# A change to a kernel

A Trainium2 kernel in Tile. Each change is traced through the code before it is run; then its result is given, and at the end why.

## The inputs

From the reference program:

~~~python
D_MODEL = 2048
BATCH = 1
SEQ = 1024
DEPTH = 1
DEC_BATCH = 8
DEC_SEQ = 16
PAST_LEN = 1024
CHUNK = 64
Q_BLOCK = 128
D_MIX = D_MODEL
D_POOL = D_MIX // 2
POOL_WINDOWS = (2, 4, 8, 16)
N_POOL_GROUPS = len(POOL_WINDOWS)
POOL_GROUP = D_POOL // N_POOL_GROUPS
POOL_HIST = max(POOL_WINDOWS) - 1
N_HEADS = 8
D_NOPE = 128
D_ROPE = 64
D_V = 128
D_MLA = N_HEADS * D_V
Q_RANK = D_MODEL // 4
KV_RANK = D_MODEL // 8
D_PLE = 256
ROPE_THETA = 10000.0
EPS = 1e-6
ATTN_SCALE = (D_NOPE + D_ROPE) ** -0.5
NEG_INF = -1e30
D_IN = 2 * D_POOL + Q_RANK + KV_RANK + D_ROPE + D_MLA
SPLIT_IDX = (D_POOL, 2 * D_POOL, 2 * D_POOL + Q_RANK, 2 * D_POOL + Q_RANK + KV_RANK,
             2 * D_POOL + Q_RANK + KV_RANK + D_ROPE)
kernel_name = 'hymba_pool_mla_streaming_step'
_drawn_inputs = setup_inputs
def setup_inputs(seed: int = 0) -> dict:
    key = jax.random.key(seed)
    ks = jax.random.split(key, 32)
    f32 = jnp.float32
    def nrm(k, shape, scale=1.0):
        return jax.random.normal(k, shape, f32) * scale
    def gain(k, n):
        return 1.0 + 0.1 * jax.random.normal(k, (DEPTH, n), f32)
    return {
        'x_prompt': nrm(ks[0], (BATCH, SEQ, D_MODEL)),
        'x_sample': nrm(ks[1], (DEC_BATCH, DEC_SEQ, D_MODEL)),
        'cache_ckv': nrm(ks[2], (DEPTH, DEC_BATCH, PAST_LEN, KV_RANK)),
        'cache_krope': nrm(ks[3], (DEPTH, DEC_BATCH, PAST_LEN, D_ROPE)),
        'state_pool': nrm(ks[4], (DEPTH, DEC_BATCH, POOL_HIST, D_POOL)),
        'p_prompt': nrm(ks[5], (DEPTH, BATCH, SEQ, D_PLE)),
        'p_sample': nrm(ks[6], (DEPTH, DEC_BATCH, DEC_SEQ, D_PLE)),
        'norm_g': gain(ks[7], D_MODEL),
        'w_in': nrm(ks[8], (DEPTH, D_MODEL, D_IN), D_MODEL ** -0.5),
        'q_norm_g': gain(ks[9], Q_RANK),
        'w_uq': nrm(ks[10], (DEPTH, Q_RANK, N_HEADS * (D_NOPE + D_ROPE)), Q_RANK ** -0.5),
        'kv_norm_g': gain(ks[11], KV_RANK),
        'w_ukv': nrm(ks[12], (DEPTH, KV_RANK, N_HEADS * (D_NOPE + D_V)), KV_RANK ** -0.5),
        'q_nope_g': gain(ks[13], D_NOPE),
        'q_rope_g': gain(ks[14], D_ROPE),
        'k_nope_g': gain(ks[15], D_NOPE),
        'k_rope_g': gain(ks[16], D_ROPE),
        'w_pool': nrm(ks[17], (DEPTH, N_POOL_GROUPS, POOL_GROUP, POOL_GROUP), POOL_GROUP ** -0.5),
        'pool_scale': gain(ks[18], D_POOL),
        'w_out': nrm(ks[19], (DEPTH, D_MIX, D_MODEL), D_MIX ** -0.5),
        'ple_norm_g': gain(ks[20], D_MODEL),
        'w_ple_gate': nrm(ks[21], (DEPTH, D_MODEL, D_MODEL), D_MODEL ** -0.5),
        'b_ple_gate': nrm(ks[22], (DEPTH, D_MODEL), 0.01),
        'w_ple': nrm(ks[23], (DEPTH, D_PLE, D_MODEL), D_PLE ** -0.5),
    }
def setup_inputs(seed=0):
    import zlib
    import numpy as np
    out = dict(_drawn_inputs(seed))
    spreads = {}
    factors = {'cache_ckv': 3.057,
     'cache_krope': 5.722,
     'q_norm_g': 8.0,
     'q_nope_g': 8.0,
     'q_rope_g': 8.0,
     'k_nope_g': 8.0,
     'ple_norm_g': 3.262,
     'b_ple_gate': 53.412}
    for name, (base, spread) in spreads.items():
        noise = np.random.default_rng([zlib.crc32(name.encode()), seed]).standard_normal(out[name].shape)
        drawn = base * np.exp(spread * noise) if base else spread * noise
        out[name] = __import__('jax').numpy.asarray(drawn.astype(out[name].dtype))
    for name, factor in factors.items():
        out[name] = (out[name] * factor).astype(out[name].dtype)
    return out
~~~

## The kernel

This version passes the check below. Parts that the changes do not touch are left out, as marked.

~~~python
from contextlib import ExitStack
import concourse.bass as bass
from concourse import mybir
F32 = mybir.dt.float32
F32R = mybir.dt.float32r
I32 = mybir.dt.int32
AF = mybir.ActivationFunctionType
ALU = mybir.AluOpType
AX = mybir.AxisListType
PSUM = bass.MemoryType.PSUM
DRAM = bass.MemoryType.DRAM
D = 2048
SEQ = 1024
NB = 8
NS = 16
NTOK = SEQ + NB * NS
P = 128
# ... lines 18 to 23 stand in the diff
DR = 64
QR = 512
KVR = 256
EPS = 1e-6
SCALE = (DN + DR) ** -0.5
NEG = -1e30
RSQRT_SEED = 1597463007.0
WKC = 4
GAINS = (("norm_g", KT), ("ple_norm_g", KT), ("q_norm_g", 4), ("kv_norm_g", 2), ("b_ple_gate", KT), ("pool_scale", 8),
         ("q_nope_g", 1), ("k_nope_g", 1))
class K:
    def __init__(self, tc, io):
        self.tc, self.nc, self.io = tc, tc.nc, io
        self.n = 0
        self.queue = []
    def later(self, gen):
        if next(gen, self) is not self:
            self.queue.append(gen)
    def tick(self):
        self.queue = [g for g in self.queue if next(g, self) is not self]
    def name(self, s):
        self.n += 1
        return f"{s}_{self.n}"
    def t(self, pool, shape, tag, dt=F32, **kw):
        return pool.tile(shape, dt, tag=tag, name=self.name(tag), **kw)
    def split(self, hi, lo, src, scale=None, eng=None):
        nc = self.nc
        eng = eng or nc.vector
        if scale is None:
            nc.scalar.activation(hi, src, AF.Copy)
            eng.tensor_tensor(lo, src, hi, ALU.subtract)
        else:
            nc.scalar.activation(hi, src, AF.Copy, scale=scale)
            eng.scalar_tensor_tensor(lo, src, scale, hi, ALU.mult, ALU.subtract)
    def mm3(self, out, sh, sl, mh, ml, start, stop):
        mm = self.nc.tensor.matmul
        mm(out, sh, mh, start=start, stop=False)
        mm(out, sl, mh, start=False, stop=False)
        self.last = mm(out, sh, ml, start=False, stop=stop)
    def rsqrt(self, pool, y, v, tag):
        ve = self.nc.vector
        shape = list(y.shape)
        a = self.t(pool, shape, tag + "a")
        ve.tensor_scalar(y.bitcast(I32), v.bitcast(I32), -0.5, RSQRT_SEED, ALU.mult, ALU.add)
        for _ in range(3):
            ve.tensor_tensor(a[:], y, y, ALU.mult)
            ve.scalar_tensor_tensor(a[:], a[:], -0.5, v, ALU.mult, ALU.mult)
            ve.scalar_tensor_tensor(y, a[:], 1.5, y, ALU.add, ALU.mult)
    def spread(self, pool, ps, out, r):
        nc = self.nc
        n = r.shape[1]
        rb = self.t(pool, [P, n, P], "sq")
        nc.vector.tensor_copy(rb[:], r[:].unsqueeze(2).to_broadcast([P, n, P]))
        for j in range(n):
            nc.tensor.transpose(ps[:, j * P:(j + 1) * P], rb[:, j, :], self.ident[:])
        nc.scalar.activation(out[:], ps[:, :n * P], AF.Copy)
def load_w(k, wp, src, chunks=range(KT // WKC), scales=None, bufs=5):
    nc = k.nc
    out = {}
    for c in chunks:
        raw = k.t(wp, [P, WKC, P], "wraw", bufs=3)
        nc.sync.dma_start(raw[:], src[:, c * WKC:(c + 1) * WKC, :])
        hi = k.t(wp, [P, WKC, P], "wh", F32R, bufs=bufs)
        lo = k.t(wp, [P, WKC, P], "wl", F32R, bufs=bufs)
        if scales is None:
            k.split(hi[:], lo[:], raw[:])
        else:
            for j in range(WKC):
                kt = c * WKC + j
                k.split(hi[:, j, :], lo[:, j, :], raw[:, j, :], scales[:, kt:kt + 1])
        out[c] = (hi, lo)
    return out
def project(k, ps, w, xh, xl, kts=range(KT)):
    for i, kt in enumerate(kts):
        hi, lo = w[kt // WKC]
        j = kt % WKC
        k.mm3(ps, hi[:, j, :], lo[:, j, :], xh[:, i, :], xl[:, i, :], i == 0, i == len(kts) - 1)
def phase1(k, sc):
    tc, nc, io = k.tc, k.nc, k.io
    es, left = ExitStack(), ExitStack()
    ap = [left.enter_context(tc.tile_pool(name="p1a", bufs=1, reuse_waits="tile")),
          es.enter_context(tc.tile_pool(name="p1b", bufs=1, side="right", reuse_waits="tile"))]
    wp = es.enter_context(tc.tile_pool(name="p1w", bufs=1, side="right", reuse_waits="tile"))
    rp = es.enter_context(tc.tile_pool(name="p1r", bufs=1, side="right", reuse_waits="tile"))
    mp = es.enter_context(tc.tile_pool(name="p1m", bufs=1, space=PSUM, reuse_waits="tile"))
    xh, xl = zip(*[[k.t(ap[t > 0], [P, KT, TB], f"A{t}{x}", F32R) for x in "hl"] for t in range(NT)])
    R = [k.t(rp, [P, TB], f"R{t}") for t in range(NT)]
# ... lines 111 to 116 left out
    def weights(kind, ct):
        if kind != "kr":
            return load_w(k, wp, io["w_in"][ct])
        out = []
        for c in range(KT // WKC):
            raw = k.t(wp, [P, WKC, DR], "wraw", bufs=3)
            nc.sync.dma_start(raw[:], io["w_kr"][:, c * WKC:(c + 1) * WKC, :])
            hl = k.t(wp, [P, WKC, P], "wh", F32R, bufs=5)
            k.split(hl[:, :, :DR], hl[:, :, DR:], raw[:])
            out.append(hl)
        return out
    k.ones = k.t(k.cp, [P, P], "ones")
# ... lines 129 to 131 left out
    with tc.tile_pool(name="p1x", bufs=1, side="right", reuse_waits="tile") as xp:
# ... lines 133 to 144 left out
    def row_factor(xp, t, j):
        part, v, r = stats[t]
# ... lines 147 to 177 left out
    def gated(pool, kind, n, t, w):
        ps = mm_bank()
        project(k, ps[:, :TB], w, xh[t], xl[t])
        k.tick()
        ev = k.t(pool, [P, TB], "ev", bufs=3)
# ... lines 183 to 185 left out
    with tc.tile_pool(name="p1c", bufs=1, side="right", reuse_waits="tile") as lp:
# ... lines 187 to 189 left out
        acc = {}
        for i, (kind, ct) in enumerate(cts[:7]):
            w, wn = (w0 if i == 0 else wn), weights(*cts[i + 1])
            for t in range(NT):
# ... lines 194 to 206 left out
                first = ct in (20, 16)
                last = ct in (21, 19)
                n = ct - (20 if kind == "ckv" else 16)
                ev = k.t(lp, [P, TB], "ev", bufs=3)
# ... lines 211 to 215 left out
                else:
                    sq = k.t(lp, [P, TB], "sq")
# ... lines 218 to 221 left out
        for i in range(2):
            w, wn = wn, weights(*cts[8 + i])
            for t in range(NT):
                gated(lp, "gp", i, t, w)
    with tc.tile_pool(name="p1p", bufs=1, side="right", reuse_waits="tile") as pp:
# ... lines 227 to 229 left out
        late = None
        for i, (kind, ct) in enumerate(cts[9:]):
            w, wn = wn, weights(*(cts[10 + i] if 10 + i < len(cts) else ("gm", 22)))
            for t in range(NT):
# ... lines 234 to 238 left out
                if late:
                    pool.mix(*late)
                    late = None
# ... lines 242 to 244 left out
                late = (ct // 2, t) if ct % 2 else None
        w, wn = wn, weights("gm", 23)
# ... lines 247 to 250 left out
    gp = es.enter_context(tc.tile_pool(name="p1g", bufs=1, side="right", reuse_waits="tile"))
    for i in range(1, 8):
        w, wn = wn, weights("gm", 23 + i) if i < 7 else None
# ... lines 254 to 261 left out
    nc, io = k.nc, k.io
# ... lines 263 to 275 left out
def rope_key(k, lp, aux_bank, ps, R, kc, ks, t, sc):
# ... lines 277 to 284 left out
    hl = k.t(lp, [P, 3, P], "krhl")
# ... lines 286 to 297 left out
    sl = slice(3 * t, 3 * t + 3)
# ... lines 299 to 309 left out
class Pool:
    def __init__(self, k, pp, aux_bank, inv, sc):
        self.k, self.pp, self.aux, self.inv, self.sc = k, pp, aux_bank, inv, sc
        self.d = {}
        self.prev = None
    def weights(self, g):
        k, pp = self.k, self.pp
        raw = k.t(pp, [P, 2, 256], "pwraw")
        k.nc.sync.dma_start(raw[:], k.io["w_pool"][g])
        self.wh = k.t(pp, [P, 2, 256], "pwh", F32R)
        self.wl = k.t(pp, [P, 2, 256], "pwl", F32R)
        k.split(self.wh[:], self.wl[:], raw[:])
    def window(self, u, n, out, w, lead=()):
        k, pp, nc = self.k, self.pp, self.k.nc
        L = n + HIST
        shape = [P] + list(lead) + [L]
# ... lines 326 to 337 left out
    def tile(self, ct, t, ps, R):
        k, pp, nc, io, sc = self.k, self.pp, self.k.nc, self.k.io, self.sc
        g, c2 = divmod(ct, 2)
        w = 2 << g
        d = k.t(pp, [P, TB], f"d{c2}", bufs=3 if c2 == 0 else 1)
        self.d[c2, t] = d
        n = TB if t < NT - 1 else SEQ - TB * (NT - 1)
        u = k.t(pp, [P, HIST + n], "u", bufs=2)
        if t == 0:
            nc.gpsimd.memset(u[:, :HIST], 0.0)
        else:
            nc.gpsimd.tensor_copy(u[:, :HIST], self.prev[:, TB:TB + HIST])
        self.prev = u
        nc.vector.tensor_tensor(u[:, HIST:], ps[:, :n], R[:, :n], ALU.mult)
        s = self.window(u[:], n, d[:, :n], w)
        if t == 0:
            m = w - 1
            x = k.t(pp, [P, 16], "head")
            nc.vector.tensor_tensor(x[:, :m], s[:, HIST:HIST + m], self.inv[:, :m], ALU.mult)
            nc.vector.tensor_tensor(d[:, :m], x[:, :m], u[:, HIST:HIST + m], ALU.subtract)
        if t == NT - 1:
            nc.sync.dma_start(io["npool"][ct][:, 0, :], u[:, n:n + HIST])
            us = k.t(pp, [P, NB, HIST + NS], "us")
            nc.sync.dma_start(us[:, :, :HIST], io["state_pool"][ct])
            nc.vector.tensor_tensor(us[:, :, HIST:], ps[:, n:TB].rearrange("p (b s) -> p b s", b=NB),
                                    R[:, n:].rearrange("p (b s) -> p b s", b=NB), ALU.mult)
            self.window(us[:], NS, d[:, n:].rearrange("p (b s) -> p b s", b=NB), w, (NB,))
            nc.sync.dma_start(io["npool"][ct][:, 1:, :], us[:, :, NS:])
    def mix(self, g, t):
        k, pp, nc, sc = self.k, self.pp, self.k.nc, self.sc
        hl = []
# ... lines 369 to 373 left out
        for o in range(2):
            n = 2 * g + o
            gate = k.t(pp, [P, TB], "ev", bufs=3)
            nc.sync.dma_start(gate[:], sc["gp"][t][:, n, :])
            ps = self.aux()
            sl = slice(o * P, (o + 1) * P)
# ... lines 380 to 384 left out
    nc, io, cp = k.nc, k.io, k.cp
# ... lines 386 to 392 left out
    k.ident = k.t(cp, [P, P], "ident")
class Embed:
    def __init__(self, k, es, sc, banks, bufs=2):
        self.k, self.sc, self.banks, self.bufs = k, sc, banks, bufs
        self.at = None
        self.pl = es.enter_context(k.tc.tile_pool(name="p5a", bufs=1, side="right", reuse_waits="tile"))
        self.pp = es.enter_context(k.tc.tile_pool(name="p5p", bufs=1, space=PSUM, reuse_waits="tile"))
    def block(self, t, cts=range(KT), bank=None):
        k, nc, io, pl = self.k, self.k.nc, self.k.io, self.pl
        if t != self.at:
            self.at = t
            self.ph = k.t(pl, [P, 2, TB], "h", F32R)
            self.pl_ = k.t(pl, [P, 2, TB], "l", F32R)
            for c in range(2):
                raw = k.t(pl, [P, TB], "raw")
                nc.scalar.dma_start(raw[:], io["pT"][t][:, c, :])
                k.split(self.ph[:, c, :], self.pl_[:, c, :], raw[:])
        for ct in cts:
            raw = k.t(pl, [P, 2, P], "wraw", bufs=4)
            nc.scalar.dma_start(raw[:], io["w_ple"][ct])
            wh = k.t(pl, [P, 2, P], "wh", F32R, bufs=self.bufs)
            wl = k.t(pl, [P, 2, P], "wl", F32R, bufs=self.bufs)
            k.split(wh[:], wl[:], raw[:])
            ps = bank() if bank and ct % 3 else k.t(self.pp, [P, 512], "p", bufs=self.banks)
            for c in range(2):
                k.mm3(ps[:, :TB], wh[:, c, :], wl[:, c, :], self.ph[:, c, :], self.pl_[:, c, :], c == 0, c == 1)
            ev = k.t(pl, [P, TB], "ev", bufs=2)
            nc.vector.tensor_copy(ev[:], ps[:, :TB])
            nc.scalar.dma_start(self.sc["ple"][t][:, ct, :], ev[:])
class Shared:
    def __init__(self, k):
        self.left = ExitStack()
        pl = self.left.enter_context(k.tc.tile_pool(name="mid", bufs=1, reuse_waits="tile"))
        self.wkh = k.t(pl, [P, 2, H * DN], "wkh", F32R)
        self.wkl = k.t(pl, [P, 2, H * DN], "wkl", F32R)
    def late(self, k, es):
        pr = es.enter_context(k.tc.tile_pool(name="midr", bufs=1, side="right", reuse_waits="tile"))
# ... lines 430 to 436 left out
def phase2(k, sc, sh, fill):
    tc, nc, io = k.tc, k.nc, k.io
    NQ = H * NS
    es = ExitStack()
    pl = es.enter_context(tc.tile_pool(name="p2a", bufs=1, reuse_waits="tile"))
    def bank(tag):
        return k.t(pp, [P, 512], tag, bufs=5 if tag == "pb" else 2)
    def raw_w(shape, src):
        raw = k.t(pl, shape, "raw", bufs=2)
        nc.sync.dma_start(raw[:], src)
        return raw
    def latent(nm, j, n, g, sfx="", bufs=2):
        t, cols = blk(j)
        pool = pl if nm == "ckv" and not sfx else pq
        raw = k.t(pool, [P, n, P], "raw" + nm + sfx, bufs=bufs if nm == "ckv" else 1)
# ... lines 452 to 456 left out
        hi = k.t(pool, [P, n, P], nm + "h" + sfx, F32R, bufs=bufs)
        lo = k.t(pool, [P, n, P], nm + "l" + sfx, F32R, bufs=bufs)
# ... lines 459 to 464 left out
    def load_kv(c):
        sl = slice((c % 2) * 512, (c % 2 + 1) * 512)
# ... lines 467 to 475 left out
    def inv_norms(*xs):
        v = k.t(pw, [P, len(xs), H], f"v{len(xs)}", bufs=2)
        r = k.t(pw, [P, len(xs), H], f"r{len(xs)}", bufs=2)
        for i, x in enumerate(xs):
            dim = x.shape[2]
            sq = k.t(pw, [P, H, dim], "sq")
# ... lines 482 to 494 left out
    def keys(j):
        ch, cl, _ = ckv[j]
        kn = k.t(pw, [P, H, DN], "kn")
        vv = k.t(pw, [P, H, DN], "vv")
        for c in range(4):
            ps = bank("pb")
            w = (wk, wv)[c // 2]
            sl = slice((c % 2) * 512, (c % 2 + 1) * 512)
# ... lines 503 to 505 left out
            src = ps[:].rearrange("p (h d) -> p h d", h=4)
# ... lines 507 to 522 left out
    def queries(j):
        ch, cl, _ = cq[j]
# ... lines 525 to 557 left out
    def hl(tag, shape, src):
        hi, lo = k.t(pw, shape, tag + "h", F32R), k.t(pw, shape, tag + "l", F32R)
        k.split(hi[:], lo[:], src)
        return hi, lo
    def latent_queries(g, q):
        w = hl("sw", [P, 4, KVR], raw_w([P, 4, KVR], io["w_kT"][:, 4 * g:4 * g + 4, :])[:])
        for rt in range(2):
            ps = k.t(pp, [P, 4, P], "pb", bufs=5)
            rs = slice(rt * P, (rt + 1) * P)
# ... lines 567 to 571 left out
    def own_keys(c8):
# ... lines 573 to 585 left out
        for c in range(2):
            ps = bank("pb")
            sl = slice(c * 512, (c + 1) * 512)
            for rt in range(2):
                k.mm3(ps[:], ch[:, rt, :], cl[:, rt, :], wk[0][:, rt, sl], wk[1][:, rt, sl], rt == 0, rt == 1)
            sq = k.t(pw, [P, 4, DN], "sq")
# ... lines 592 to 613 left out
        raw = k.t(pl, [P, H, P], "raw", bufs=2)
# ... lines 615 to 619 left out
    pp = es.enter_context(tc.tile_pool(name="p2p", bufs=1, space=PSUM, reuse_waits="tile"))
    pq = es.enter_context(tc.tile_pool(name="p2c", bufs=1, reuse_waits="tile"))
    pw = es.enter_context(tc.tile_pool(name="p2b", bufs=1, reuse_waits="tile"))
    cq = {8: latent("cq", 8, 4, k.q_norm_g)}
    wq = [(k.t(pq, [P, 4, TB], f"wqh{g}", F32R), k.t(pq, [P, 4, TB], f"wql{g}", F32R)) for g in range(4)]
    for g in range(4):
        for i in range(2):
            sl = slice(2 * i, 2 * i + 2)
# ... lines 628 to 636 left out
    def query_steps(j):
        _, qn, qr = queries(j)
# ... lines 639 to 648 left out
    def run(gen):
        k.tick()
        k.later(gen)
# ... lines 652 to 673 left out
def out_units(k, pl, pp, wp, sc):
    nc, io = k.nc, k.io
    mix = [(k.t(pl, [P, 8, TB], f"M{t}h", F32R), k.t(pl, [P, 8, TB], f"M{t}l", F32R)) for t in range(NT)]
    def fill(t, cs):
        for c in cs:
            raw = k.t(pl, [P, TB], "mraw", bufs=6)
            nc.sync.dma_start(raw[:], sc["mixp"][t][:, c, :])
            k.split(mix[t][0][:, c, :], mix[t][1][:, c, :], raw[:], eng=(nc.gpsimd, nc.vector)[c % 2])
    state = {"last": False}
    def units():
        w = load_w(k, wp, io["w_out"][0], range(2), bufs=4)
        for ct in range(KT):
            wn = load_w(k, wp, io["w_out"][ct + 1], range(2), bufs=4) if ct + 1 < KT else None
# ... lines 687 to 696 left out
def attend_prompt(k, sc):
    tc, nc, io = k.tc, k.nc, k.io
    es, left = ExitStack(), ExitStack()
    pl = left.enter_context(tc.tile_pool(name="p3a", bufs=1, reuse_waits="tile"))
# ... lines 701 to 703 left out
    def rope_keys():
        for t in range(NT):
# ... lines 706 to 708 left out
            sl = slice(t * TB, t * TB + n)
            k.split(krh[:, sl], krl[:, sl], raw[:, :n], eng=nc.gpsimd)
    def load(h, f):
        cols = slice(f * HW, (f + 1) * HW)
        eng = nc.gpsimd
        def pair(tag, src, shape):
            raw = k.t(pl, shape, "raw", bufs=4)
            nc.sync.dma_start(raw[:], src)
            hi = k.t(pl, shape, tag + "h", F32R, bufs=3)
            lo = k.t(pl, shape, tag + "l", F32R, bufs=3)
            k.split(hi[:], lo[:], raw[:], eng=eng)
            return hi, lo
        q = pair("q", sc["qT"][h][:, cols], [P, HW])
        kk = pair("k", sc["kT"][h][:, cols], [P, HW])
        raw = k.t(pl, [P, HW], "raw", bufs=4)
        for i in range(2):
            nc.sync.dma_start(raw[i * DR:(i + 1) * DR, :], sc["qrT"][h][:, cols])
        st = k.t(pl, [P, HW], "stk", F32R, bufs=3)
        nc.scalar.activation(st[:], raw[:], AF.Copy)
        eng.tensor_tensor(st[DR:, :], raw[DR:, :], st[DR:, :], ALU.subtract)
        v = pair("v", sc["v"][h][:, f * 4:(f + 1) * 4, :], [P, 4, DN])
        return q, kk, st, v
    class Head:
        def __init__(self, h, first):
            self.h = h
            self.parts = [first]
            self.pts = {}
            self.gate = k.t(wl, [P, SEQ], "gate")
            self.out = k.t(wl, [P, SEQ], "out")
            for t in range(NT):
                n = min(TB, SEQ - t * TB)
                nc.sync.dma_start(self.gate[:, t * TB:t * TB + n], sc["gm"][t][:, h, :n])
# ... lines 741 to 761 left out
        def turn(self, j, e):
            qq = slice((j % 2) * P, (j % 2 + 1) * P)
            for c in range(0, j + 1, 4):
                n = min(4, j + 1 - c)
                if (j // 2, c) not in self.pts:
                    self.pts[j // 2, c] = [k.t(wl, [P, 4, 256], f"pt{x}", F32R, bufs=3) for x in "hl"]
                pth, ptl = self.pts[j // 2, c]
                tp = k.t(pp, [P, 4, P], "t", bufs=2)
                for x in range(n):
                    nc.tensor.transpose(tp[:, x, :], e[:, (c + x) * P:(c + x + 1) * P], k.ident[:])
                nc.scalar.activation(pth[:, :n, qq], tp[:, :n, :], AF.Copy)
                nc.vector.tensor_tensor(ptl[:, :n, qq], tp[:, :n, :], pth[:, :n, qq], ALU.subtract)
        def values(self, i):
            o = k.t(pp, [P, 256], "o", bufs=1)
            last = 2 * i + 1
            for kt in range(last + 1):
                vh, vl = self.parts[kt // 4][3]
                pth, ptl = self.pts[i, kt // 4 * 4]
                qq = slice(P if kt == last else 0, 256)
                x = kt % 4
                k.mm3(o[:, qq], vh[:, x, :], vl[:, x, :], pth[:, x, qq], ptl[:, x, qq], kt == 0, kt == last)
            w = slice(i * 256, (i + 1) * 256)
            nc.vector.tensor_tensor(self.out[:, w], o[:], self.gate[:, w], ALU.mult)
            if i == 3:
                for t in range(NT):
                    n = min(TB, SEQ - t * TB)
                    nc.sync.dma_start(sc["mixm"][t][:, self.h, :n], self.out[:, t * TB:t * TB + n])
    part = load(0, 0)
    rope_keys()
    yield
    wp = es.enter_context(tc.tile_pool(name="w", bufs=1, side="right", reuse_waits="tile"))
    fs = ExitStack()
    fp = fs.enter_context(tc.tile_pool(name="p3f", bufs=1, side="right", reuse_waits="tile"))
    pp = fs.enter_context(tc.tile_pool(name="p3p", bufs=1, space=PSUM, reuse_waits="tile"))
    wl = left.enter_context(tc.tile_pool(name="p3b", bufs=1, reuse_waits="tile"))
    fill, units, state = out_units(k, fp, pp, wp, sc)
    late = None
    for h in range(H):
        hd = Head(h, part)
        for j in range(8):
            e = hd.scores(j)
            if h == 0 and j < 6:
                fill(j // 2, range(j % 2 * 4, j % 2 * 4 + 4))
            if late:
                late[0].values(late[1])
                late = None
            if j == 0:
                hd.parts.append(load(h, 1))
            if j == 4 and h + 1 < H:
                part = load(h + 1, 0)
            if j > (2 if h == 0 else 4 if h == H - 1 else 1):
                next(units, None)
            hd.turn(j, e)
            if j % 2:
# ... lines 816 to 827 stand in the diff
    t, o = divmod(j, TB // P)
    return t, slice(o * P, (o + 1) * P)
def attend_samples(k, sc, sh, between, fill):
    tc, nc, io = k.tc, k.nc, k.io
    es = ExitStack()
    bp = es.enter_context(tc.tile_pool(name="p4w", bufs=1, side="right", reuse_waits="tile"))
    kp = tc.tile_pool(name="p4k", bufs=1, reuse_waits="tile")
    kb = kp.__enter__()
    pp = es.enter_context(tc.tile_pool(name="p4p", bufs=1, space=PSUM, reuse_waits="tile"))
    NQ = H * NS
    NK = 9
    HK = 4
    KW = 448
    wkh, wkl, qp, qr, lnew, cnw = sh.wkh, sh.wkl, sh.qp, sh.qr, sh.lnew, sh.cnw
    def heads(a):
        return a.rearrange("p (h s) -> p h s", s=NS)
    def queries(b):
        m = m3[b % 2]
        k.split(m[0][:, :, P:], m[1][:, :, P:], qp[:, :, b, :])
        qhl = k.t(kb, [P, 2 * NQ], "qhl", F32R, bufs=2)
        k.split(qhl[:, :NQ], qhl[:, NQ:], qr[:, b, :])
        return m, qhl
    def keys(b, f):
        cols = slice(f * HK * P, (f + 1) * HK * P)
        raw = k.t(kb, [P, 2, HK * P], "raw", bufs=2)
# ... lines 853 to 855 left out
        k.split(ch[:], cl[:], raw[:], eng=nc.gpsimd if b + f else nc.vector)
        kraw = k.t(kb, [P, HK * P], "kraw", bufs=2)
        for i in range(2):
            nc.sync.dma_start(kraw[i * DR:(i + 1) * DR, :], io["cache_krT"][b][:, cols])
        ks = k.t(kb, [P, HK * P], "ks", F32R, bufs=2)
        nc.scalar.activation(ks[:], kraw[:], AF.Copy)
        nc.vector.tensor_tensor(ks[DR:, :], kraw[DR:, :], ks[DR:, :], ALU.subtract)
        return ch, cl, ks
    def scores(b, f, l, q, ch, cl, ks):
# ... lines 865 to 867 left out
        for j in range(HK):
            c = slice(j * P, (j + 1) * P)
# ... lines 870 to 879 left out
            sq = k.t(kb, [P, H * DN], "sq", bufs=2)
# ... lines 881 to 891 left out
        eng = nc.vector if b == NB - 1 and f else nc.gpsimd
        eng.tensor_tensor(lv, lv, ls[:, :, NQ:2 * NQ], ALU.add)
        eng.tensor_tensor(lv, lv, ls[:, :, 2 * NQ:], ALU.add)
    def weigh(b, l):
# ... lines 896 to 923 left out
        rs = k.t(bp, [P, 1], "rsum")
# ... lines 925 to 928 left out
        for rt in range(2):
            nc.tensor.transpose(a[:, rt, :], on[:, rt * P:(rt + 1) * P], k.ident[:])
        for rt in range(2):
            nc.vector.tensor_copy(pv[:, rt, :, b, :], heads(a[:, rt, :]))
    first = keys(0, 0)
    pv = k.t(bp, [P, 2, H, NB, NS], "pv")
    m3 = [[k.t(kb, [P, 2, P + NQ], f"m3{x}{i}", F32R) for x in "hl"] for i in range(2)]
# ... lines 936 to 938 left out
    cn = [[k.t(bp, [P, HK, KVR + 2], f"cn{x}{i}", F32R) for x in "hl"] for i in range(3)]
    for pair in cn:
        for tl, v in zip(pair, (1.0, 0.0)):
            nc.scalar.activation(tl[:, :, KVR:], k.ones[:, :2 * HK].rearrange("p (a b) -> p a b", b=2), AF.Copy, scale=v)
    pend = None
    for b in range(NB):
        q = queries(b)
        l = k.t(bp, [P, NK, NQ], "l", bufs=2)
        for f in range(2):
            scores(b, f, l, q, *(keys(b, f) if b + f else first))
# ... lines 949 to 954 left out
    yield
    weigh(*pend)
    with tc.issue_after(sh.last.ins):
        fill(lambda: k.t(pp, [P, 3, 512], "k", bufs=2)[:, 0, :])
    gate = k.t(bp, [P, H, P], "gate")
    nc.sync.dma_start(gate[:], sc["gm"][NT - 1][:, :, TB - P:])
    for g in range(4):
        raw = k.t(bp, [P, 2, 2 * DN], "raw", bufs=2)
        nc.sync.dma_start(raw[:], io["w_kv"][:, :, 1024 + g * 256:1280 + g * 256])
        wvh = k.t(bp, [P, 2, 2 * DN], "wvh", F32R, bufs=3)
        wvl = k.t(bp, [P, 2, 2 * DN], "wvl", F32R, bufs=3)
        k.split(wvh[:], wvl[:], raw[:])
        ps = k.t(pp, [P, 3, 512], "k", bufs=2)[:, 0, :2 * P].rearrange("p (a q) -> p a q", a=2)
        for i in range(2):
            h = 2 * g + i
            hs = slice(i * DN, (i + 1) * DN)
            ph = k.t(bp, [P, 2, NB * NS], "ph", F32R, bufs=2)
            pl_ = k.t(bp, [P, 2, NB * NS], "pl", F32R, bufs=2)
            k.split(ph[:], pl_[:], pv[:, :, h, :, :].rearrange("p r b s -> p r (b s)"))
            for rt in range(2):
                k.mm3(ps[:, i, :], wvh[:, rt, hs], wvl[:, rt, hs], ph[:, rt, :], pl_[:, rt, :], rt == 0, rt == 1)
        gs = gate[:, 2 * g:2 * g + 2, :]
        nc.vector.tensor_tensor(gs, ps, gs, ALU.mult)
# ... lines 978 to 1065 stand in the diff
    sc = {}
    for n, w in (("ckv", 2), ("cq", 4), ("gp", 8), ("gm", 8), ("mixp", 8), ("mixm", 8), ("hp", KT), ("ple", KT)):
        a = sc[n + "_all"] = k.t(dp, [P, w, NTOK], n)
# ... lines 1069 to 1075 stand in the diff
    sc["qrT"] = k.t(dp, [H, DR, NTOK], "qrT")
    return sc
def layer(tc, io):
    k = K(tc, io)
    with tc.tile_pool(name="dram", bufs=1, space=DRAM) as dp, tc.tile_pool(name="const", bufs=1) as cp:
        sc = scratch(dp, k)
        k.cp = cp
        first = phase1(k, sc)
        next(first)
        shared = Shared(k)
        with ExitStack() as es:
            proj = phase2(k, sc, shared, lambda: embed.block(0, range(16)))
            next(proj)
            next(first)
            shared.late(k, es)
            embed = Embed(k, es, sc, 1)
            next(proj)
            embed.block(1, range(8))
            next(proj)
            def between(b):
                if b == 0:
                    embed.block(1, range(8, 16))
            samples = attend_samples(k, sc, shared, between, lambda bank: embed.block(2, bank=bank))
            next(samples)
            shared.left.close()
# ... lines 1101 to 1112 stand in the diff
    x = np.concatenate([i["x_prompt"].reshape(SEQ, D), i["x_sample"].reshape(NB * NS, D)])
    o["xT"] = c(x.reshape(NT, TB, KT, P).transpose(0, 3, 2, 1))
    o["xN"] = c(x.reshape(9, P, D))
    p = np.concatenate([i["p_prompt"].reshape(SEQ, 256), i["p_sample"].reshape(NB * NS, 256)])
    o["pT"] = c(p.reshape(NT, TB, 2, P).transpose(0, 3, 2, 1))
    w = i["w_in"][0]
    kr = 2048 + QR + KVR
    wn = np.concatenate([w[:, :kr], w[:, kr + DR:]], axis=1)
    def tiles(a):
        r, n = a.shape
        return c(a.reshape(r // P, P, n // P, P).transpose(2, 1, 0, 3))
    def cols(a):
        return c(a.reshape(-1, P).T)
    o["w_in"] = tiles(wn)
    o["w_kr"] = c(w[:, kr:kr + DR].reshape(KT, P, DR).transpose(1, 0, 2))
    o["w_out"], o["w_ple_gate"], o["w_ple"] = (tiles(i[n][0]) for n in ("w_out", "w_ple_gate", "w_ple"))
    o["w_uq"] = c(i["w_uq"][0].reshape(4, P, 4, TB).transpose(2, 1, 0, 3))
    kv = i["w_ukv"][0].reshape(KVR, H, 2, DN)
    o["w_kv"] = c(kv.reshape(2, P, H, 2, DN).transpose(1, 0, 3, 2, 4).reshape(P, 2, 2 * H * DN))
    o["w_kT"] = c(kv[:, :, 0, :].transpose(2, 1, 0))
    o["w_pool"] = c(i["w_pool"][0].reshape(4, 2, P, 256).transpose(0, 2, 1, 3))
    o["gains"] = np.concatenate([cols(i[n]) for n, _ in GAINS], axis=1)
    for n in ("q_rope_g", "k_rope_g"):
        g = i[n][0]
        o[n + "2"] = c(np.stack([g, np.concatenate([g[DR // 2:], g[:DR // 2]])]))
    o["state_pool"] = c(i["state_pool"][0].reshape(NB, HIST, 8, P).transpose(2, 3, 0, 1))
    ck = i["cache_ckv"][0]
    o["cache_n"] = c(ck.reshape(NB, 8, P, KVR).transpose(0, 2, 1, 3))
    o["cache_T"] = c(ck.reshape(NB, 1024, 2, P).transpose(0, 3, 2, 1))
    o["cache_krT"] = c(i["cache_krope"][0].transpose(0, 2, 1))
    o["ident"] = np.eye(P, dtype=np.float32)
    pos = np.concatenate([np.arange(SEQ), np.tile(np.arange(1024, 1024 + NS), NB)]).astype(np.float32)
    inv = (10000.0 ** (-np.arange(0, DR, 2) / DR)).astype(np.float32)
    ang = (pos[:, None] * inv[None, :]).astype(np.float64)
    cs, sn = np.cos(ang).astype(np.float32), np.sin(ang).astype(np.float32)
    o["rope_cos"] = c(np.concatenate([cs, cs], axis=1).reshape(9, P, DR).transpose(1, 0, 2))
    o["rope_sin"] = c(np.concatenate([-sn, sn], axis=1).reshape(9, P, DR).transpose(1, 0, 2))
    o["inv_cnt"] = np.tile(np.float32(1) / np.arange(1, 17, dtype=np.float32), (P, 1))
# ... lines 1151 to 1160 stand in the diff
    return (c(y[:SEQ].reshape(1, SEQ, D)), c(y[SEQ:].reshape(NB, NS, D)),
            c(ckv[:SEQ].reshape(1, 1, SEQ, KVR)), c(kr[:SEQ].reshape(1, 1, SEQ, DR)), c(pool[:1].reshape(1, 1, HIST, 8 * P)),
            c(ckv[SEQ:].reshape(1, NB, NS, KVR)), c(kr[SEQ:].reshape(1, NB, NS, DR)),
            c(pool[1:].reshape(1, NB, HIST, 8 * P)))
def kernel(**inputs):
    import numpy as np
    import concourse.bacc as bacc
    import concourse.tile as tile
    from concourse.bass_utils import run_bass_kernel_spmd
    arrays = layouts(np, {n: np.asarray(a) for n, a in inputs.items()})
    nc = bacc.Bacc("TRN2", target_bir_lowering=False, num_devices=1)
    io = {n: nc.dram_tensor(n, a.shape, F32, kind="ExternalInput").ap() for n, a in arrays.items()}
    for n, s in _OUTS.items():
        io[n] = nc.dram_tensor(n, s, F32, kind="ExternalOutput").ap()
    with tile.TileContext(nc, schedule_with_timeline_sim=True) as tc:
# ... lines 1176 to 1178 left out
~~~

## The check

Each version is built for the chip and then run in the instruction-level simulator with its race detector on. The run must end, and the outputs must be finite and agree with the reference within bounds. A version can fail by a data race, a semaphore race, a deadlock, NaN or inf, wrong values, a read of memory that it has not written, or a refusal by the build. The simulator fills memory that was never written with NaN and refuses most reads of bytes that still belong to an earlier tile. Tile gives a tile its slot at its first write; tiles of one tag take their slots in the order in which the code first writes them, while other ready work may be reordered; a deadlock over slots is found when the kernel is built.

## Change 1, to the kernel above

~~~diff
--- before.py
+++ after.py
@@ -18,6 +18,9 @@
 KT = D // P
 TB = 384
 NT = NTOK // TB
+NF = 448
+NR = NTOK - 2 * NF
+REST = slice(2 * NF, NTOK)
 HIST = 15
 H = 8
 DN = 128
@@ -816,12 +819,11 @@
                 late = hd, j // 2
     late[0].values(late[1])
     left.close()
-    yield wp
+    yield
     state["last"] = True
     for _ in units:
         pass
     fs.close()
-    yield
     es.close()
     yield
 def blk(j):
@@ -978,88 +980,232 @@
         nc.sync.dma_start(sc["mixm"][NT - 1][:, 2 * g:2 * g + 2, TB - P:], gs)
     es.close()
     yield
-def phase5(k, sc, wp):
+class Quick:
+    OPS = ("11", "S2", "12", "S1", "S3", "22", "S4")
+    def __init__(self, k, op, tp, wp, ep, bank):
+        self.k, self.op, self.tp, self.wp, self.ep, self.bank = k, op, tp, wp, ep, bank
+        self.turn = 0
+    def lo_engine(self):
+        self.turn += 1
+        return (self.k.nc.gpsimd, self.k.nc.vector, self.k.nc.vector)[self.turn % 3]
+    def operands(self, load):
+        k, nc = self.k, self.k.nc
+        A = {}
+        def put(n, j, src):
+            hl = [k.t(self.op, [P, NF], f"{n}_{j}{x}", F32R) for x in "hl"]
+            k.split(hl[0][:], hl[1][:], src, eng=self.lo_engine())
+            A[n, j] = hl
+        for j in range(4):
+            a11, a12, a21, a22 = [k.t(self.tp, [P, NF], f"a{i}") for i in range(4)]
+            load(a11, 0, j)
+            load(a21, 1, j)
+            load(a22, 1, j + 4)
+            load(a12, 0, j + 4)
+            put("11", j, a11[:])
+            s = k.t(self.tp, [P, NF], "as")
+            nc.gpsimd.tensor_tensor(s[:], a21[:], a22[:], ALU.add)
+            put("S1", j, s[:])
+            put("22", j, a22[:])
+            nc.gpsimd.tensor_tensor(a21[:], a11[:], a21[:], ALU.subtract)
+            put("S3", j, a21[:])
+            nc.gpsimd.tensor_tensor(s[:], s[:], a11[:], ALU.subtract)
+            put("S2", j, s[:])
+            put("12", j, a12[:])
+            nc.gpsimd.tensor_tensor(a12[:], a12[:], s[:], ALU.subtract)
+            put("S4", j, a12[:])
+        return A
+    def raw(self, src, i):
+        raw = self.k.t(self.wp, [P, WKC, P], "wraw", bufs=6)
+        self.k.nc.sync.dma_start(raw[:], src[:, i * WKC:(i + 1) * WKC, :])
+        return raw
+    def hl(self, src, eng=None):
+        out = [self.k.t(self.wp, [P, WKC, P], f"w{x}", F32R, bufs=7) for x in "hl"]
+        self.k.split(out[0][:], out[1][:], src[:], eng=eng)
+        return out
+    def sums(self, src, m, c):
+        k, nc = self.k, self.k.nc
+        b11, b12 = self.raw(src[2 * m], 2 * c), self.raw(src[2 * m + 1], 2 * c)
+        W = {1: self.hl(b11)}
+        b22, b21 = self.raw(src[2 * m + 1], 2 * c + 1), self.raw(src[2 * m], 2 * c + 1)
+        t1, t2, t4 = [k.t(self.wp, [P, WKC, P], "wt", bufs=3) for _ in range(3)]
+        nc.gpsimd.tensor_tensor(t1[:], b12[:], b11[:], ALU.subtract)
+        nc.gpsimd.tensor_tensor(t2[:], b22[:], t1[:], ALU.subtract)
+        W[6] = self.hl(t2)
+        W[2] = self.hl(b21)
+        W[5] = self.hl(t1)
+        nc.gpsimd.tensor_tensor(b12[:], b22[:], b12[:], ALU.subtract)
+        W[7] = self.hl(b12)
+        nc.gpsimd.tensor_tensor(t4[:], b21[:], t2[:], ALU.subtract)
+        W[4] = self.hl(t4)
+        W[3] = self.hl(b22)
+        return W
+    def product(self, ps, A, n, w, start):
+        for j in range(4):
+            first, last = j == 0, j == 3
+            ah, al = A[n, j]
+            mm = self.k.nc.tensor.matmul
+            sh, sl = w[0][:, j, :], w[1][:, j, :]
+            mm(ps, sh, ah[:], start=start and first, stop=False, skip_group_check=not start)
+            mm(ps, sl, ah[:], start=False, stop=False, skip_group_check=not start)
+            mm(ps, sh, al[:], start=False, stop=last, skip_group_check=not start)
+    def run(self, src, c, A, prior, done):
+        k, nc, ep = self.k, self.k.nc, self.ep
+        n = len(src) // 2
+        W = self.sums(src, 0, c)
+        late = None
+        def plus(s, q):
+            if q is None:
+                return s
+            nc.gpsimd.tensor_tensor(q[:], q[:], s[:], ALU.add)
+            return q
+        for m in range(n + 1):
+            if m < n:
+                Wn = self.sums(src, m + 1, c) if m + 1 < n else None
+                c0, c1 = 2 * m, 2 * m + 1
+                a, b, d = [self.bank()[:, :NF] for _ in range(3)]
+                self.product(a, A, "11", W[1], True)
+                s1 = k.t(ep, [P, NF], "s1", bufs=2)
+                nc.scalar.activation(s1[:], a, AF.Copy)
+            if late:
+                late[0]()
+            if m < n:
+                self.product(b, A, "S2", W[6], True)
+                u2 = k.t(ep, [P, NF], "u2", bufs=2)
+                nc.vector.tensor_tensor(u2[:], b, s1[:], ALU.add)
+            if late:
+                late[1]()
+            if m < n:
+                self.product(a, A, "12", W[2], False)
+                done(c0, 0, a, prior(c0, 0))
+                self.product(d, A, "S1", W[5], True)
+                self.product(b, A, "S3", W[7], False)
+                u3 = k.t(ep, [P, NF], "u3")
+                nc.vector.tensor_tensor(u3[:], b, s1[:], ALU.add)
+                done(c1, 1, d, plus(u3, prior(c1, 1)))
+                def rest0(b=b, w=W[4], s1=s1, c0=c0):
+                    self.product(b, A, "22", w, False)
+                    done(c0, 1, b, plus(s1, prior(c0, 1)))
+                def rest1(d=d, w=W[3], u2=u2, c1=c1):
+                    self.product(d, A, "S4", w, False)
+                    done(c1, 0, d, plus(u2, prior(c1, 0)))
+                late = rest0, rest1
+                W = Wn
+    def plain(self, src, c, X, done):
+        k = self.k
+        def weights(ct):
+            return [self.hl(self.raw(src[ct], 2 * c + i), (k.nc.vector, k.nc.gpsimd)[i * (ct % 2)]) for i in range(2)]
+        w = weights(0)
+        for ct in range(len(src)):
+            wn = weights(ct + 1) if ct + 1 < len(src) else None
+            ps = self.bank()[:, :NR]
+            for j in range(8):
+                hi, lo = w[j // 4]
+                k.mm3(ps, hi[:, j % 4, :], lo[:, j % 4, :], X[0][:, j, :], X[1][:, j, :], j == 0, j == 7)
+            done(ct, ps)
+            w = wn
+def phase5(k, sc):
     tc, nc, io = k.tc, k.nc, k.io
     es = ExitStack()
-    ep = es.enter_context(tc.tile_pool(name="p6e", bufs=1, reuse_waits="tile"))
-    ms = ExitStack()
-    mp = ms.enter_context(tc.tile_pool(name="p6m", bufs=1, reuse_waits="tile"))
+    xp = es.enter_context(tc.tile_pool(name="p6x", bufs=1, reuse_waits="tile"))
+    def remainder(src, scales=None):
+        X = [k.t(xp, [P, 8, NR], f"X{x}", F32R) for x in "hl"]
+        for j in range(8):
+            raw = k.t(xp, [P, NR], "xraw", bufs=3)
+            nc.sync.dma_start(raw[:], src[:, j, REST])
+            k.split(X[0][:, j, :], X[1][:, j, :], raw[:], None if scales is None else scales[:, j:j + 1])
+        return X
+    X = remainder(sc["mixm_all"])
+    yield
+    pp = es.enter_context(tc.tile_pool(name="p6p", bufs=1, space=PSUM, reuse_waits="tile"))
+    wp = es.enter_context(tc.tile_pool(name="p6w", bufs=1, side="right", reuse_waits="tile"))
+    op = es.enter_context(tc.tile_pool(name="p6o", bufs=1, reuse_waits="tile"))
+    tp = es.enter_context(tc.tile_pool(name="p6t", bufs=1, reuse_waits="tile"))
+    ep = es.enter_context(tc.tile_pool(name="p6e", bufs=1, side="right", reuse_waits="tile"))
+    blocks = slice(0, NF), slice(NF, 2 * NF), REST
     def bank():
         return k.t(pp, [P, 512], "mm", bufs=7)
-    def ev():
-        return k.t(ep, [P, TB], "ev", bufs=5)
-    def block(pool, t, tag, n):
-        return k.t(pool, [P, n, TB], f"{tag}{t}h", F32R), k.t(pool, [P, n, TB], f"{tag}{t}l", F32R)
-    def fill(b, c, src):
-        raw = ev()
-        nc.sync.dma_start(raw[:], src)
-        k.split(b[0][:, c, :], b[1][:, c, :], raw[:])
-    mix = [block(mp, t, "M", KT // 2) for t in range(NT)]
-    for t in range(NT):
-        for c in range(KT // 2):
-            fill(mix[t], c, sc["mixm"][t][:, c, :])
-    yield
-    pp = es.enter_context(tc.tile_pool(name="p6p", bufs=1, space=PSUM, reuse_waits="tile"))
-    ap = es.enter_context(tc.tile_pool(name="p6a", bufs=1, side="right", reuse_waits="tile"))
-    res = [block(ap, t, "A", KT) for t in range(NT - 1)]
-    acc = [k.t(ep, [P, TB], f"R{t}") for t in range(NT)]
-    half = range(KT // 2, KT)
-    def w_out(ct):
-        return load_w(k, wp, io["w_out"][ct], (2, 3), bufs=4)
-    def w_gate(ct):
-        return load_w(k, wp, io["w_ple_gate"][ct], scales=k.ple_norm_g, bufs=4)
-    w = w_out(0)
-    for ct in range(KT):
-        wn = w_out(ct + 1) if ct + 1 < KT else None
-        for t in range(NT):
-            ps = bank()
-            project(k, ps[:, :TB], w, *mix[t], half)
-            h = ev()
-            nc.sync.dma_start(h[:], sc["hp"][t][:, ct, :])
-            nc.vector.tensor_tensor(h[:], ps[:, :TB], h[:], ALU.add)
-            if t < NT - 1:
-                k.split(res[t][0][:, ct, :], res[t][1][:, ct, :], h[:])
-            else:
-                nc.sync.dma_start(sc["h"][:, ct, :], h[:])
-            if ct == 0:
-                nc.scalar.activation(acc[t][:], h[:], AF.Square)
-            else:
-                sq = k.t(ep, [P, TB], "sq")
-                nc.scalar.activation(sq[:], h[:], AF.Square)
-                nc.gpsimd.tensor_tensor(acc[t][:], acc[t][:], sq[:], ALU.add)
-        w = wn
-    ms.close()
-    w = w_gate(0)
-    lp = es.enter_context(tc.tile_pool(name="p6l", bufs=1, reuse_waits="tile"))
-    res.append(block(lp, NT - 1, "A", KT))
-    for c in range(KT):
-        fill(res[-1], c, sc["h"][:, c, :])
-    R = acc
-    for t in range(NT):
+    qk = Quick(k, op, tp, wp, ep, bank)
+    acc = [k.t(ep, [P, NF if t < 2 else NR], f"R{t}") for t in range(3)]
+    def tile(tag, t, bufs=3):
+        return k.t(ep, [P, NF], tag, bufs=bufs)[:, :NF if t < 2 else NR]
+    def load(tag, src, ct, t, bufs=3):
+        q = tile(tag, t, bufs)
+        nc.sync.dma_start(q, src[:, ct, blocks[t]])
+        return q
+    def residual(ct, t, ps, q):
+        h = tile("o", t)
+        nc.vector.tensor_tensor(h, ps, q, ALU.add)
+        nc.sync.dma_start(sc["h"][:, ct, blocks[t]], h)
+        if ct == 0:
+            nc.scalar.activation(acc[t][:], h, AF.Square)
+        else:
+            sq = tile("sq", t, 1)
+            nc.scalar.activation(sq, h, AF.Square)
+            nc.gpsimd.tensor_tensor(acc[t][:], acc[t][:], sq, ALU.add)
+    def before(ct, t):
+        return load("q", sc["hp_all"], ct, t)
+    def rows(src):
+        def fill(a, t, c):
+            nc.sync.dma_start(a[:], src[:, c, blocks[t]])
+        return fill
+    def factors(t):
+        n = 112 if t < 2 else P
+        w = acc[t].shape[1] // n
         a = k.t(pp, [P, 512], "aux")
-        for j in range(3):
-            nc.tensor.matmul(a[:, j:j + 1], acc[t][:, j * P:(j + 1) * P], k.ones[:, :1], start=True, stop=True)
-        v = k.t(ep, [P, 3], "v", bufs=2)
-        r = k.t(ep, [P, 3], "r", bufs=2)
-        nc.vector.tensor_scalar(v[:], a[:, :3], 1.0 / D, EPS, ALU.mult, ALU.add)
-        k.rsqrt(ep, r[:], v[:], "rs")
-        k.spread(ep, k.t(pp, [P, 512], "aux"), R[t], r)
-    for ct in range(KT):
-        wn = w_gate(ct + 1) if ct + 1 < KT else None
-        for t in range(NT):
-            hi, lo = res[t]
-            ps = bank()
-            project(k, ps[:, :TB], w, hi, lo)
-            e, g = ev(), ev()
-            nc.sync.dma_start(e[:], sc["ple"][t][:, ct, :])
-            h = ev()
-            nc.gpsimd.tensor_tensor(h[:], hi[:, ct, :], lo[:, ct, :], ALU.add)
-            nc.vector.tensor_tensor(g[:], ps[:, :TB], R[t][:], ALU.mult)
-            nc.scalar.activation(g[:], g[:], AF.Sigmoid, bias=k.b_ple_gate[:, ct:ct + 1])
-            nc.vector.tensor_tensor(g[:], g[:], e[:], ALU.mult)
-            nc.vector.tensor_tensor(g[:], g[:], h[:], ALU.add)
-            nc.sync.dma_start(io["yT"][ct][:, t, :], g[:])
-        w = wn
+        for j in range(w):
+            nc.tensor.matmul(a[:n, j:j + 1], acc[t][:, j * n:(j + 1) * n], k.ones[:, :1], start=True, stop=True)
+        v = k.t(ep, [P, 4], "v", bufs=2)[:n, :w]
+        r = k.t(ep, [P, 4], "r", bufs=2)[:n, :w]
+        nc.vector.tensor_scalar(v, a[:n, :w], 1.0 / D, EPS, ALU.mult, ALU.add)
+        k.rsqrt(ep, r, v, "rs")
+        rb = k.t(tp, [P, 4, P], "rb")[:n, :w, :]
+        nc.vector.tensor_copy(rb, r.unsqueeze(2).to_broadcast([n, w, P]))
+        ps = k.t(pp, [P, 512], "aux")
+        for j in range(w):
+            nc.tensor.transpose(ps[:, j * n:(j + 1) * n], rb[:, j, :], k.ident[:n, :n])
+        nc.scalar.activation(acc[t][:], ps[:, :w * n], AF.Copy)
+    A = qk.operands(rows(sc["mixm_all"]))
+    w_out = [io["w_out"][ct][:, 8:, :] for ct in range(KT)]
+    qk.plain(w_out, 0, X, lambda ct, ps: residual(ct, 2, ps, before(ct, 2)))
+    X = remainder(sc["h"], k.ple_norm_g)
+    qk.run(w_out, 0, A, before, residual)
+    def normed(first):
+        def fill(a, t, c):
+            c += first
+            nc.sync.dma_start(a[:], sc["h"][:, c, blocks[t]])
+            nc.vector.scalar_tensor_tensor(a[:], a[:], k.ple_norm_g[:, c:c + 1], acc[t][:], ALU.mult, ALU.mult)
+        return fill
+    def keep(ct, t, ps, q):
+        o = tile("o", t)
+        if q is None:
+            nc.scalar.activation(o, ps, AF.Copy)
+        else:
+            nc.vector.tensor_tensor(o, ps, q, ALU.add)
+        nc.sync.dma_start(sc["part"][:, ct, blocks[t]], o)
+    def gate(ct, t, ps, q):
+        e, h = load("e", sc["ple_all"], ct, t, 2), load("h", sc["h"], ct, t, 2)
+        o = tile("o", t)
+        nc.vector.tensor_tensor(o, ps, q, ALU.add)
+        if t == 2:
+            nc.vector.tensor_tensor(o, o, acc[2][:], ALU.mult)
+        nc.scalar.activation(o, o, AF.Sigmoid, bias=k.b_ple_gate[:, ct:ct + 1])
+        nc.vector.tensor_tensor(o, o, e, ALU.mult)
+        nc.gpsimd.tensor_tensor(o, o, h, ALU.add)
+        nc.sync.dma_start(io["yT"][ct][:, blocks[t]], o)
+    def partial(ct, t):
+        return load("q", sc["part"], ct, t)
+    w_gate = [io["w_ple_gate"][ct] for ct in range(KT)]
+    for t in range(3):
+        factors(t)
+    for c in range(2):
+        A = qk.operands(normed(8 * c))
+        if c == 0:
+            qk.plain(w_gate, c, X, lambda ct, ps: keep(ct, 2, ps, None))
+            X = remainder(sc["h"][:, 8:, :], k.ple_norm_g[:, 8:])
+            qk.run(w_gate, c, A, lambda ct, t: None, keep)
+        else:
+            qk.plain(w_gate, c, X, lambda ct, ps: gate(ct, 2, ps, partial(ct, 2)))
+            qk.run(w_gate, c, A, partial, gate)
     es.close()
     yield
 def scratch(dp, k):
@@ -1069,7 +1215,8 @@
         sc[n] = [a[:, :, t * TB:(t + 1) * TB] for t in range(NT)]
     for n in ("s_ckv", "s_cq", "krT2"):
         sc[n] = [k.t(dp, [P, TB], f"{n}{t}") for t in range(NT)]
-    sc["h"] = k.t(dp, [P, KT, TB], "h2")
+    sc["h"] = k.t(dp, [P, KT, NTOK], "h2")
+    sc["part"] = k.t(dp, [P, KT, NTOK], "part")
     sc["kT"] = k.t(dp, [H, DN, SEQ], "kT")
     sc["v"] = k.t(dp, [H, P, 8, DN], "v")
     sc["qT"] = k.t(dp, [H, DN, SEQ], "qT")
@@ -1101,12 +1248,11 @@
             prompt = attend_prompt(k, sc)
             next(prompt)
             next(samples)
-        wp = next(prompt)
-        last = phase5(k, sc, wp)
+        next(prompt)
+        last = phase5(k, sc)
         next(last)
         next(prompt)
         next(last)
-        next(prompt)
 def layouts(np, i):
     c = np.ascontiguousarray
     o = {}
@@ -1151,10 +1297,10 @@
     b = np.arange(P) // NS
     o["own"] = np.where(b[:, None] == np.arange(NB)[None, :], 0.0, NEG).astype(np.float32)
     return o
-_OUTS = {"yT": (KT, P, NT, TB), "ckvT": (NT, P, 2, TB), "krope": (P, 9, DR), "npool": (8, P, 9, HIST)}
+_OUTS = {"yT": (KT, P, NTOK), "ckvT": (NT, P, 2, TB), "krope": (P, 9, DR), "npool": (8, P, 9, HIST)}
 def results(np, r):
     c = np.ascontiguousarray
-    y = r["yT"].transpose(2, 3, 0, 1).reshape(NTOK, D)
+    y = r["yT"].transpose(2, 0, 1).reshape(NTOK, D)
     ckv = r["ckvT"].transpose(0, 3, 2, 1).reshape(NTOK, KVR)
     kr = r["krope"].transpose(1, 0, 2).reshape(NTOK, DR)
     pool = r["npool"].transpose(2, 3, 0, 1).reshape(9, HIST, 8 * P)
~~~

### Trace

1. The hunks in order.
 - Constants: NF=448, NR=1152−896=256, REST=896:1152.
 - `attend_prompt`: one yield goes, and `wp` is no longer handed on.
 - `Quick`: tags `a0..a3`, `as`, `{n}_{j}{x}`, `wraw`(6), `wh`/`wl`(7 each), `wt`(3), `s1`(2), `u2`(2), `u3`(1).
 - `phase5`: pools p6x, p6o, p6t on the left and p6w, p6e on the right. PSUM tags are `mm`(7) and `aux`(1).
 - DRAM: `sc["h"]` grows to NTOK columns and `sc["part"]` is new.
 - `layer`, `yT` and `results`: one generator step fewer, and a flat token axis.

2. Algebra. The operands are S1=a21+a22, S2=S1−a11, S3=a11−a21 and S4=a12−S2. The weights are t1=b12−b11, t2=b22−t1, b22−b12, and t4=b21−t2.
 - Bank `a` holds P1, then adds "12"·b21, giving C11.
 - `u2` is P6+P1. Bank `b` becomes P6+P7, and `u3` is `b`+P1.
 - `d` is P5, and P5+u3 is C22.
 - `rest0`: b+a22·t4+s1 is C21, handed to `done(c0, 1, ...)`, token block 1 and output c0.
 - `rest1`: P5+S4·b22+u2 is C12, handed to `done(c1, 0, ...)`.
 The reversed sign of t4 matches the plus in `rest0`. The algebra is correct.

3. In-place updates. `a21[:] = a11 - a21` comes after `s` and the last use of a21. `s` is overwritten after `put("S1", j, s[:])`. `b12` is overwritten after t1 read it. Every one is a tile access that Tile orders.

4. PSUM accumulation. Does `product(a, A, "12", W[2], False)` overwrite P1? The first product used start=True on j=0, which sets the bits of 448 columns. Every later matmul has start=False, so it adds where the bit is set. The PSUM page of the Trainium skill permits a synchronised read of a partial sum, and nothing else starts a group in that bank while it lives. The ScalarE and VectorE reads are ordered with the PE writes by Tile's bank tracking. 448 fp32 is 1792 bytes, inside a 2 KiB bank.

5. PSUM slots. In trip m=1, `a,b,d` join the previous `b,d`, so at most five banks of seven are needed. In the last trip (m=8) only the two old ones remain. `aux` adds one bank: eight in all. It fits.

6. Weight slots. Trip 0: `sums(0)` fills seven pairs, in order 1,6,2,5,7,4,3. `sums(1)` is coded before the products of m=0. Its W1 waits for "11" of m=0, W6 for "S2", then "12", "S1", "S3". Its W4 waits for "11" of m=1, and its W3 for `rest0` of m=0, which the code puts after "11" of m=1. Does that close a cycle? That "11" needs only W1 of m=1, already written; `rest0` needs bank b and W4 of m=0, both complete. The same holds in a middle trip. `s1`'s activation is other ready work and can pass the waiting splits on ScalarE. At m=7 `Wn` is None and at m=8 only the two late products run. No cycle is found.

7. b22 of m lives until W3 is split, which waits for `rest0` of m−1. That product needs only older weights, so the raws drain. `wt` is three, and t4's release waits for W4 alone. `s1` of m+1 coexists with `s1` of m, needing 2; `u2` likewise; `u3` is consumed within its trip. `q`, `o`, `e`, `h` are used within one `done`.

8. Who writes what is read. `X` at first reads `mixm_all` columns 896..1151: heads wrote up to 1023 (t=2, n=256), and samples wrote `TB - P:` before the final `next(samples)` returned. `left.close()` follows the last head. `hp_all` is completed by `for _ in units`, before `last` resumes. `X = remainder(sc["h"], ...)` reads REST of tiles 0..7, all stored by `plain`'s residual. `part` is written by `keep` for each ct and t in the c=0 pass before `partial` reads it. All are pool tiles, so overlaps across 384/448 boundaries are tracked.

9. Norm factors. R is complete after plain plus run. For t<2, n=112 and w=4: the matmul output is [112,1], the transpose [112,128] with a 112×112 identity gives [128,112], and 4·112=448. For t=2, 2·128=256. `normed` multiplies gain and R for t<2; the remainder carries gain only, and `if t == 2` multiplies the summed product by R. Each is applied once.

10. Pool order. `w` and p3f close in `prompt`'s last step before p6w opens on the right; p6x opens after `left.close()`. Space in bytes per partition:
 - p6x: 8192+8192+3072=19456.
 - p6o: 56·1792=100352.
 - p6t: 5·1792+2048=11008.
 - p6w: 12288+28672+6144=47104.
 - p6e: s1, u2, u3 8960; q, o 10752; sq 1792; e, h 7168; R 4608; small tiles about 160; together 33440.
 The sum is 211360. The SBUF page gives about 208 KiB, leaving about 1,500. Printed const tiles are ident 512, ones 512 and 64 gain columns 256, if these stay in const: 1280, leaving about 200. Remaining const lines are left out, so the total cannot be formed; no overflow is shown.

11. Operand legality. VectorE adds take one PSUM input, and GpSimd touches only SBUF. Outputs of splits are F32R tiles of matching shape. In `keep`, `q` may be the bare tile `u3`, `s1` or `u2` without `[:]`, because `prior` returns None. Does the builder take a bare tile? No printed line settles it; `skip_group_check` is likewise shown only here.

12. Output. `yT` stores [ct][:, blocks]; transpose(2,0,1) yields token by (ct,P), matching D. Precision keeps the three-product split after fp32 sums; one level of this scheme adds a few roundings, which should be small.

13. Forecast. No printed line yields a race, stale read, cycle or wrong product. The riskiest access is the reopened accumulation in `a`, `b` and `d`; `start=start and first` closes it. What remains is a build refusal over the narrow SBUF margin or the bare tile. A pass is expected.

Verdict before the run: it passes the check (chance of passing: 74 in 100).

### Result

The version read memory that it had not written, or went out of bounds.

~~~text
RuntimeError: Attempt to read data for sbuf tensor R1_2989_17365 (id: 2323) accessed memory that's potentially conflicting with
  - M1h_2097_12927 (line 51, 
~~~

## Trying a fix

The message refuses a read of `R1_2989_17365` (id 2323) because its bytes still belong to `M1h_2097_12927`; "line 51" follows that second name, and there the text is cut. `R1` is `acc[1]` in p6e, and `M1h` is the mix tile of `out_units`, whose pool closed earlier. In `run`, trip m=0 calls `done(c1, 1, ...)`, so `residual` first meets t=1 with ct=1. Its `else` adds into `acc[1]`, which nothing has written. The ct=0 call for t=1 sits in `rest0`, run in trip m=1, and would overwrite that sum. The added line `if ct == 0:` together with the late `rest0` sets this off. A repair can start each sum at its block's first call: ct=1 for t=1, ct=0 for t=0 and t=2. Changing the test leaves the product order alone.

~~~diff
--- before.py
+++ after.py
@@ -1137,5 +1137,5 @@
         nc.vector.tensor_tensor(h, ps, q, ALU.add)
         nc.sync.dma_start(sc["h"][:, ct, blocks[t]], h)
-        if ct == 0:
+        if ct == (1 if t == 1 else 0):
             nc.scalar.activation(acc[t][:], h, AF.Square)
         else:
~~~

Block 1 now writes all 448 columns of `R1` at ct=1, and ct=0 adds later, so all 16 squares enter once. Blocks 0 and 2 already begin at ct=0. No tile, byte or slot is added. The message names placed memory, so the space total and the bare tile in `keep` most likely passed the build. A second fault in the gate passes, or a value outside the bounds, could still have been hidden. Chance of passing: 88 in 100.

The patched version passed the check.

The pass confirms the cause and cures it: `R1` is written at its first call and every later square is added. It also confirms that the bare tile and the space total were no obstacle. The new test relies on ct=1 being block 1's first call, so a reordering of `run` that changes a block's first call would break it again. It gives up no part of the change. The patched version was not run on a chip.

## Why change 1 failed

The rule comes from the code: the branch in `residual` that initialises `acc[t]` has to be taken by the first call for that t. The old loop had ct outside and t inside, so ct 0 came first for every block and protected the same test.

On a chip (not run) the stale sum would later be overwritten by the ct 0 `Square`, dropping ct 1: 128 of 2048 features are missing from the mean square of 448 tokens. By the code, that is wrong output, not only a checker's objection.

The trace in hindsight. Step 9 went wrong: "R is complete after plain plus run." It checked the shapes in `factors` but assumed that `residual` filled `acc`. No step took `if ct == 0:` and ran it against the call order. Step 2 had already written down "`rest0`: ... handed to `done(c0, 1, ...)`, token block 1 and output c0", and step 6 placed `rest0` of m=0 in the trip m=1. Listing the (ct, t) pairs of `run` gives (0,0), (1,1), then (0,1), (1,0), so block 1 starts with ct 1.

Step 8, on who writes before the first read, covered the DRAM tiles and left out `acc`. Step 13's "No printed line yields a race, stale read, cycle or wrong product" is therefore false too: the printed else branch of `residual` is the stale read. The access that failed was that one, not the reopened accumulation that step 13 called riskiest.

The sum of 211360 bytes in step 10 holds, and so does the fit of the `mm` banks in step 5. The bare tile and the space margin raised in the forecast did not fail: the patched version keeps both and passes.

To carry over. When a loop is replaced by a schedule that delivers results in another order, list the delivered (index, block) pairs and check, for each accumulator, that a branch keyed on an index being 0 is still the first one to touch it.
